# A change to a kernel

A Trainium2 kernel in Tile. Each change is traced through the code before it is run; then its result is given, and at the end why.

## The inputs

From the reference program:

~~~python
D_MODEL = 1024
BATCH = 1
SEQ = 2048
DEPTH = 1
CHUNK = 64
MEM_LEN = 256
FOX_HEADS = 8
FOX_HEAD_DIM = 64
FOX_WIDTH = FOX_HEADS * FOX_HEAD_DIM
POOL_WIDTH = D_MODEL - FOX_WIDTH
POOL_WINDOWS = (2, 4, 8, 16)
POOL_GROUPS = len(POOL_WINDOWS)
POOL_GROUP_DIM = POOL_WIDTH // POOL_GROUPS
IN_COLS = 3 * FOX_WIDTH + POOL_WIDTH + FOX_HEADS
MEM_HEADS = 4
MEM_HEAD_DIM = 128
MEM_WIDTH = MEM_HEADS * MEM_HEAD_DIM
D_FF = ((-(-8 * D_MODEL // 3) + 255) // 256) * 256
Q_BLOCK = 128
EPS = 1e-6
kernel_name = "fox_pool_hybrid_encoder"
_drawn_inputs = setup_inputs
def setup_inputs(seed: int = 0) -> dict:
    key = jax.random.key(seed)
    ks = jax.random.split(key, 24)
    f32 = jnp.float32
    D = D_MODEL
    def nrm(k, shape, fan_in):
        return jax.random.normal(k, shape, f32) * (fan_in ** -0.5)
    def gain(k, shape):
        return 1.0 + 0.05 * jax.random.normal(k, shape, f32)
    return {
        "x": jax.random.normal(ks[0], (BATCH, SEQ, D), f32),
        "mem": jax.random.normal(ks[1], (BATCH, MEM_LEN, D), f32),
        "g_mix": gain(ks[2], (DEPTH, D)),
        "w_in": nrm(ks[3], (DEPTH, D, IN_COLS), D),
        "b_forget": 3.0 + 0.5 * jax.random.normal(ks[4], (DEPTH, FOX_HEADS), f32),
        "g_q_fox": gain(ks[5], (DEPTH, FOX_HEAD_DIM)),
        "g_k_fox": gain(ks[6], (DEPTH, FOX_HEAD_DIM)),
        "w_pool": nrm(ks[7], (DEPTH, POOL_GROUPS, POOL_GROUP_DIM, POOL_GROUP_DIM), POOL_GROUP_DIM),
        "pool_scale": gain(ks[8], (DEPTH, POOL_WIDTH)),
        "w_out": nrm(ks[9], (DEPTH, D, D), D),
        "g_mem_q": gain(ks[10], (DEPTH, D)),
        "g_mem_kv": gain(ks[11], (DEPTH, D)),
        "w_mem_q": nrm(ks[12], (DEPTH, D, MEM_WIDTH), D),
        "w_mem_kv": nrm(ks[13], (DEPTH, D, 2 * MEM_WIDTH), D),
        "g_q_mem": gain(ks[14], (DEPTH, MEM_HEAD_DIM)),
        "g_k_mem": gain(ks[15], (DEPTH, MEM_HEAD_DIM)),
        "w_mem_out": nrm(ks[16], (DEPTH, MEM_WIDTH, D), MEM_WIDTH),
        "g_ffn": gain(ks[17], (DEPTH, D)),
        "w_gate_up": nrm(ks[18], (DEPTH, D, 2 * D_FF), D),
        "w_down": nrm(ks[19], (DEPTH, D_FF, D), D_FF),
    }
def setup_inputs(seed=0):
    import zlib
    import numpy as np
    out = dict(_drawn_inputs(seed))
    spreads = {}
    factors = {'g_q_fox': 6.075,
     'g_k_fox': 5.966,
     'g_mem_q': 8.0,
     'g_mem_kv': 8.0,
     'g_q_mem': 8.0,
     'g_k_mem': 8.0,
     'g_ffn': 8.0}
    for name, (base, spread) in spreads.items():
        noise = np.random.default_rng([zlib.crc32(name.encode()), seed]).standard_normal(out[name].shape)
        drawn = base * np.exp(spread * noise) if base else spread * noise
        out[name] = __import__('jax').numpy.asarray(drawn.astype(out[name].dtype))
    for name, factor in factors.items():
        out[name] = (out[name] * factor).astype(out[name].dtype)
    return out
~~~

## The kernel

This version passes the check below. Parts that the changes do not touch are left out, as marked.

~~~python
from contextlib import ExitStack
import concourse.bass as bass
import concourse.tile as tile
from concourse import mybir
from concourse.masks import make_identity
from concourse._compat import with_exitstack
F32 = mybir.dt.float32
F32R = mybir.dt.float32r
AF = mybir.ActivationFunctionType
ALU = mybir.AluOpType
AX = mybir.AxisListType
PSUM = bass.MemoryType.PSUM
DRAM = bass.MemoryType.DRAM
P = 128
S = 2048
D = 1024
KD = D // P
NT = S // P
H = 8
DH = 64
FOXW = H * DH
POOLW = D - FOXW
NG = 4
MEM = 256
MH = 4
MW = MH * P
# ... lines 27 to 30 left out
QKVF = 3 * FOXW + H
ZB = QKVF // 4
@with_exitstack
def block_kernel(ctx: ExitStack, tc: tile.TileContext, x, xT, memT, cols, rows, w_qkvf, w_p, w_pool, w_out,
                 w_mem_q, w_mem_kv, w_mem_out, w_gu, w_down, g_ffn_row, out):
# ... lines 36 to 38 left out
    act, dve, pool, pe, sp = nc.scalar, nc.vector, nc.gpsimd, nc.tensor, nc.sync
    def opened(stack, name, bufs=1, **kw):
        return stack.enter_context(tc.tile_pool(name=name, bufs=bufs, reuse_waits="tile", **kw))
    def f(ap):
        return ap.bitcast(F32)
    def sub_hi(lo, src, hi, eng=None):
        (eng or dve).tensor_tensor(out=lo, in0=src, in1=f(hi), op=ALU.subtract)
    def mm3(ps, st, mv, first, last, goes_on=False):
        (sh, sl), (mh, ml) = st, mv
# ... lines 48 to 50 left out
    def rsqrt(outp, ms, inv_n=None):
        if inv_n is not None:
            pool.tensor_scalar(out=ms, in0=ms, scalar1=inv_n, scalar2=EPS, op0=ALU.mult, op1=ALU.add)
        else:
            pool.tensor_scalar(out=ms, in0=ms, scalar1=EPS, scalar2=None, op0=ALU.add)
        n = ms.shape[-1]
        pool.tensor_tensor(out=outp, in0=ms, in1=mhalf[:, :n], op=ALU.pow)
    cst = opened(ctx, "cst")
    dr = opened(ctx, "dr", space=DRAM)
# ... lines 60 to 62 left out
    sp.dma_start(rowt[:], rows.partition_broadcast(P))
    g_mix, g_mem_q, g_mem_kv = (colt[:, 8 * i:8 * i + 8] for i in range(3))
    pscale, gq_mem, gk_mem = colt[:, 24:28], colt[:, 28:29], colt[:, 29:30]
    gqf, gkf, bfor = rowt[:, 0:64], rowt[:, 64:128], rowt[:, 128:136]
    pinv = rowt[:, 136:200].rearrange("p (g t) -> p g t", g=NG)
# ... lines 68 to 73 left out
    gffn = cst.tile([P, KD], F32, name="gffn")
    sp.dma_start(gffn[:], g_ffn_row.rearrange("(k p) -> p k", p=P))
    mhalf = cst.tile([P, 16], F32, name="mhalf")
    pool.memset(mhalf[:], -0.5)
    gqs = cst.tile([P, 2, DH], F32, name="gqs")
    dve.tensor_scalar(out=gqs[:, 0, :], in0=gqf, scalar1=-(DH ** -0.5), scalar2=None, op0=ALU.mult)
    dve.tensor_copy(gqs[:, 1, :], gkf)
    gqm = cst.tile([P, 1], F32, name="gqm")
# ... lines 82 to 88 stand in the diff
    mkvd = dr.tile([4, P, 1024], F32, name="mkvd")
    catT = [dr.tile([FOXW, 512], F32, name=f"catT{n}") for n in range(4)]
    poolT = [dr.tile([POOLW, 512], F32, name=f"poolT{n}") for n in range(4)]
    osum = {f"t{n}": dr.tile([P, 4, 512], F32, name=f"wo_t{n}") for n in range(1, 5)}
    h1d = [dr.tile([P, D], F32, name=f"h1d{n}") for n in range(NT)]
    h2d = [dr.tile([P, D], F32, name=f"h2d{n}") for n in range(NT)]
    xTk = xT.rearrange("(k p) t -> p k t", p=P)
    B = 256
    hps = ExitStack()
    hpa = opened(hps, "hpa")
    def slab(n, pl=None, dt=F32):
        n = ("qs", "kh", "kl", "cb")[n]
        return (pl or hpa).tile([P, S], dt, tag=n, name=n, bufs=1)
    pd = [dr.tile([P, NG, 512], F32, name=f"pd{n}") for n in range(4)]
    rstdd = [dr.tile([P, 4], F32, name=f"rstdd{n}") for n in range(4)]
    xstack, lstack = ExitStack(), ExitStack()
    zp = opened(lstack, "zp")
    jp = opened(lstack, "jp")
    xp = opened(xstack, "xp", side="right")
    class Slots:
        def __init__(self, pl, shape, name, n):
            self.pl, self.shape, self.name = pl, shape, name
            self.free = list(range(n))
        def take(self, dt):
            n = self.free.pop(0)
# ... lines 114 to 125 stand in the diff
        while len(xlow) > 4:
            xsl.free.append(xlow.pop(0))
        tiles = []
        for q in qs:
            n, raw = xsl.take(F32)
            sp.dma_start(raw[:], src[:, 2 * q:2 * q + 2, b * B:(b + 1) * B])
            tiles.append((n, raw))
        return tiles
    def x_split(tiles, part=None, qs=range(4)):
        for q in qs:
# ... lines 136 to 138 left out
            if part is not None:
                sq = part.v if q == 0 else zp.tile([P, 4, P], F32, tag="st", name="sq", bufs=4)[:].rearrange("p a c -> p (a c)")
# ... lines 141 to 143 left out
            m, lo = xsl.take(F32R)
            sub_hi(lo[:], raw[:], hi[:])
            xsl.free.append(n)
            xlow.append(m)
            tiles[q] = hi, lo
    def x_part(tiles, k):
        return tuple(t_[:, k % 2] for t_ in tiles[k // 2])
    def x_parts(tiles):
        return tuple(zip(*(x_part(tiles, k) for k in range(KD))))
    def split_gain(hi, lo, raw, gain):
        act.activation(hi, raw, AF.Copy, scale=gain)
        dve.scalar_tensor_tensor(out=lo, in0=raw, scalar=gain, in1=f(hi), op0=ALU.mult, op1=ALU.subtract)
    def split(hi, lo, raw, gain=None, eng=None):
        if gain is None:
            act.copy(hi, raw)
            sub_hi(lo, raw, hi, eng)
        else:
            split_gain(hi, lo, raw, gain)
    tt = lambda o, a_, b_, op, e_=dve: e_.tensor_tensor(out=o, in0=a_, in1=b_, op=op)
    cdr = cd[:].rearrange("(h i) t -> h (i t)", h=H)
    def load_values(h):
# ... lines 165 to 181 stand in the diff
        was = ExitStack()
# ... lines 183 to 191 stand in the diff
        THIRDS = [slice(n * QKVF // 3, (n + 1) * QKVF // 3) for n in range(3)]
        def load_w_in(k):
            if k < KD - 1:
                w_raw[k] = wsl.take(F32)
                sp.dma_start(w_raw[k][1][:], w_qkvf[k * P:(k + 1) * P, :])
            else:
# ... lines 198 to 200 left out
        def split_w_in(k):
            whi[k] = wa.tile([P, QKVF], F32R, tag=f"wh{k}", name=f"wh{k}", bufs=1)
            wlo[k] = wsl.take(F32R)[1]
            if k < KD - 1:
                split(whi[k][:], wlo[k][:], w_raw[k][1][:], g_mix[:, k:k + 1])
                wsl.free.append(w_raw[k][0])
            else:
                for s, cs in zip(w_raw[k], THIRDS):
                    split(whi[k][:, cs], wlo[k][:, cs], s.t[:, :cs.stop - cs.start], g_mix[:, k:k + 1])
                    s.free()
# ... lines 211 to 213 left out
        def split_w_p(k):
            split(wph[k], wpl[k], wp_raw[k].v, g_mix[:, k:k + 1])
            wp_raw[k].free()
        def project_p(hs, ls, zs, ks, gs=range(NG)):
            per = NG // len(zs)
            for k, g in ([(k, g) for k in ks for g in range(NG)] if per == 1 else
                         [(k, g) for g in gs for k in ks]):
                mm3(zs[g // per][:, g % per], (wph[k][:, g * P:(g + 1) * P], wpl[k][:, g * P:(g + 1) * P]),
                    (hs[k], ls[k]), k == 0, k == KD - 1)
        msx2 = small([P, NT, 2], "msx2")
        msx = small([P, NT], "msx")
        rows_in = {}
        def load_rows(i):
            rows_in[i] = [Slot() for _ in range(2)]
            for a, s in enumerate(rows_in[i]):
                sp.dma_start(s.v, x[i * P:(i + 1) * P, a * TB:(a + 1) * TB])
        def square_rows(i):
            for a, s in enumerate(rows_in.pop(i)):
                act.activation(s.v, s.v, AF.Square, scale=1.0 / 32.0, accum_out=msx2[:, i, a:a + 1])
                s.free()
        def row_stats(T):
            qs_ = slice(4 * T, 4 * T + 4)
            tt(msx[:, qs_], msx2[:, qs_, 0], msx2[:, qs_, 1], ALU.add, pool)
            rsqrt(rstd[:, qs_], msx[:, qs_])
            sp.dma_start(rstdd[T][:], rstd[:, qs_])
        NB = S // B
        places = [slab(n, dt=F32R) for n in range(4)]
        for k in range(KD):
            wph[k], wpl[k] = (places[2 * c + k // 4][:, k % 4 * 512:(k % 4 + 1) * 512] for c in range(2))
        def keep_p(b, zs, i):
            st = stage("pst")
            st2 = st[:].rearrange("p a c -> p (a c)").rearrange("p (a c) -> p a c", a=2)
            if len(zs) == NG:
# ... lines 247 to 252 left out
        for q in range(4):
            xt += x_load(0, qs=(q,))
# ... lines 255 to 257 left out
        zs = [zpp.tile([P, 2, B], F32, tag="z", name="zp", bufs=4) for _ in range(NG)]
        for k in range(KD):
            if k % 2 == 0:
                x_split(xt, qs=(k // 2,))
# ... lines 262 to 265 left out
        stores = [keep_p(0, zs, i) for i in range(2)]
        xt = nxt_raw
        for b in range(1, NB):
            hs, ls = x_parts(xt)
            nxt_raw = x_load((b + 1) % NB)
            load_w_in(b)
            for s_ in stores:
                s_()
            zs = [zpp.tile([P, 2, B], F32, tag="z", name="zp", bufs=4) for _ in range(2)]
            if b >= 2:
                load_rows(b - 2)
            project_p(hs, ls, zs, range(KD), (0, 1))
            split_w_in(b - 1)
            x_split(nxt_raw)
            stores = [keep_p(b, zs, 0)]
            project_p(hs, ls, zs, range(KD), (2, 3))
            if b >= 2:
                square_rows(b - 2)
            stores.append(keep_p(b, zs, 1))
            xt = nxt_raw
        split_w_in(NB - 1)
        row_stats(0)
        for s_ in stores:
            s_()
        def project(i, j, hs, ls, ns):
            zps = {n: zpp.tile([P, ZB], F32, tag="z", name="zps", bufs=4) for n in ns}
            ts = slice(j * P, (j + 1) * P)
            for n in ns:
                sl = slice(n * ZB, (n + 1) * ZB)
                for k in range(KD):
                    mm3(zps[n][:], (hs[k][:, ts], ls[k][:, ts]), (whi[k][:, sl], wlo[k][:, sl]), k == 0, k == KD - 1)
            return zps
        def scaled(i, zps):
            z = slab(i % 2)
            for n in zps:
                act.activation(z[:, n * ZB:(n + 1) * ZB], zps[n][:], AF.Copy, scale=rstd[:, i:i + 1])
            return z
        def normed_heads(i, z):
            vq = slab(3)
            vr = vq[:, :1024].bitcast(F32R).rearrange("p (h a d) -> p h a d", h=H, a=2)
            zv = z[:, 1024:1536].rearrange("p (h d) -> p h d", h=H)
            act.copy(vr[:, :, 0, :], zv)
            sub_hi(vr[:, :, 1, :], zv, vr[:, :, 0, :])
            sp.dma_start(vd[:, :, i, :].rearrange("h p c -> p h c"), vq[:, :1024].rearrange("p (h c) -> p h c", h=H))
            dve.tensor_tensor(out=fl[:, :, i], in0=z[:, 1536:1544], in1=bfor, op=ALU.add)
            qn = vq[:, 1024:]
            qf = qn.rearrange("p (h d) -> p h d", d=DH)
            act.activation(qn, z[:, :1024], AF.Square, scale=0.125)
            ms = small([P, 2 * H], "zms", 2)
            dve.tensor_reduce(out=ms[:], in_=qf, axis=AX.X, op=ALU.add)
            rq = small([P, 2 * H], "zrq", 2)
            rsqrt(rq[:], ms[:])
            return z, qn, rq
        def split_heads(z, qn, rq):
            qf = qn.rearrange("p (h d) -> p h d", d=DH)
            qa = qn.rearrange("p (a h d) -> p a h d", a=2, h=H)
            dve.tensor_tensor(out=qf, in0=z[:, :1024].rearrange("p (h d) -> p h d", d=DH),
                              in1=rq[:].unsqueeze(2).to_broadcast([P, 2 * H, DH]), op=ALU.mult)
            dve.tensor_tensor(out=qa, in0=qa, in1=gqs[:].unsqueeze(2).to_broadcast([P, 2, H, DH]),
                               op=ALU.mult)
            zr = slab(2, dt=F32R)[:].rearrange("p (h a d) -> p h a d", h=2 * H, a=2)
            act.copy(zr[:, :, 0, :], qf)
            sub_hi(zr[:, :, 1, :], qf, zr[:, :, 0, :])
            return zr
        def to_heads(i, zr, qs):
            for q in qs:
                st = stage("st")
                tp = tpp.tile([P, 4, P], F32, tag="tp", name="tp", bufs=3)
                for e in range(4):
# ... lines 335 to 341 stand in the diff
            sp.dma_start(raw.v.rearrange("p (g c) -> p g c", g=NG), w_pool.rearrange("g c d -> c g d"))
            wpool.extend(Slot(F32R) for _ in range(2))
            split(wpool[0].v, wpool[1].v, raw.v)
            raw.free()
        def window_load(g, T):
            if g == 0:
                rbs[T] = Slot()
                sp.dma_start(rbs[T].v, rstdd[T].rearrange("t q -> (t q)").partition_broadcast(P))
            s = Slot()
            sp.dma_start(s.t[:, HIS:], pd[T][:, g])
            return s
        quad = lambda v: v.rearrange("p (k c) -> p k c", k=4)
        def window(g, T, s):
            pT = s.t
            tt(quad(pT[:, HIS:]), quad(pT[:, HIS:]), rbs[T].v.rearrange("p (t q) -> p q t", q=4), ALU.mult)
            if g == NG - 1:
                rbs.pop(T).free()
            if T == 0:
                dve.memset(pT[:, :HIS], 0.0)
            else:
                dve.tensor_copy(pT[:, :HIS], tails[g][:])
            if T < NTB - 1:
                dve.tensor_copy(tails[g][:], pT[:, TB:])
            cur = s
            for st in range(g + 1):
                sh = 1 << st
                lead = 2 * sh - 1
                nx = Slot()
                tt(nx.t[:, lead:], cur.t[:, lead:], cur.t[:, lead - sh:HIS + TB - sh], ALU.add)
                if cur is not s:
                    cur.free()
                cur = nx
            if T == 0:
                fix = small([P, HIS], "fix")
                tt(fix[:], cur.t[:, HIS:2 * HIS], pinv[:, g], ALU.mult)
                tt(fix[:], fix[:], pT[:, HIS:2 * HIS], ALU.subtract)
            mixed = pT[:, HIS:]
            dve.scalar_tensor_tensor(out=mixed, in0=cur.t[:, HIS:], scalar=1.0 / (2 << g), in1=mixed,
                                     op0=ALU.mult, op1=ALU.subtract)
            if T == 0:
                dve.tensor_copy(pT[:, HIS:2 * HIS], fix[:])
            cur.free()
            mh, ml = Slot(F32R), Slot(F32R)
            split(mh.v, ml.v, mixed)
            s.free()
            return mh, ml
        def pooled(g, T, mx):
            ps = one_bank()
            gs = slice(g * P, (g + 1) * P)
            mm3(ps[:], (wpool[0].v[:, gs], wpool[1].v[:, gs]), tuple(m.v for m in mx), True, True)
            for m in mx:
                m.free()
            po = Slot()
            def rest():
                act.activation(po.v, ps[:], AF.Copy, scale=pscale[:, g:g + 1])
                pool.dma_start(poolT[T][g * P:(g + 1) * P, :], po.v)
                po.free()
            return rest
        def out_sums_load(n):
            k, cs = n // 2, slice(n % 2 * B, (n % 2 + 1) * B)
            r = [Slot() for _ in range(3)]
            for c in range(2):
                r0 = c * FOXW + k * P
                sp.dma_start(r[c].v.rearrange("p (a c) -> p a c", a=2),
                             w_out[r0:r0 + P, :].rearrange("p (a c) -> p a c", a=2)[:, :, cs])
            return r
        def out_sums(n, r):
            k, cs = n // 2, slice(n % 2 * B, (n % 2 + 1) * B)
            b11, b12 = r[0].v[:, :B], r[0].v[:, B:]
            b21, b22 = r[1].v[:, :B], r[1].v[:, B:]
            t3 = r[2].v[:, :B]
            tt(t3, b22, b12, ALU.subtract)
            tt(b12, b12, b11, ALU.subtract)
            tt(b22, b22, b12, ALU.subtract)
            tt(b21, b21, b22, ALU.subtract)
            for nm, v in (("t3", t3), ("t1", b12), ("t2", b22), ("t4", b21)):
                pool.dma_start(osum[nm][:, k, cs], v)
            for s in r:
                s.free()
        def cumulated():
            HN = H * NT
            sa, sb = Slot(), Slot()
            cp = [sa.t[:, n * HN:(n + 1) * HN] for n in range(4)] + [sb.t[:, :HN]]
            utri, e, mn = cp[:3]
            tots, car = (t_.rearrange("p (h i) -> p h i", h=H) for t_ in cp[3:])
            pool.affine_select(out=utri, in_=ones[:], pattern=[[1, P]], compare_op=ALU.is_ge, fill=0.0, base=0,
                               channel_multiplier=-1)
            pool.memset(cp[4], 0.0)
            yield
            flv = fl[:].rearrange("p h i -> p (h i)")
            dve.tensor_scalar(out=mn, in0=flv, scalar1=0.0, scalar2=None, op0=ALU.min)
            dve.scalar_tensor_tensor(out=e, in0=mn, scalar=2.0, in1=flv, op0=ALU.mult, op1=ALU.subtract)
            act.activation(e, e, AF.Exp)
            act.activation(e, e, AF.Ln, bias=ones[:, 0:1], scale=1.0)
            yield
            dve.tensor_tensor(out=e, in0=mn, in1=e, op=ALU.subtract)
            yield
            tot = one_bank()
            pe.matmul(tot[:, :HN], lhsT=ones[:], rhs=e, start=True, stop=True)
            dve.tensor_copy(cp[3], tot[:, :HN])
            for i in range(1, NT):
                pool.tensor_tensor(out=car[:, :, i:i + 1], in0=car[:, :, i - 1:i], in1=tots[:, :, i - 1:i], op=ALU.add)
            yield
            loc = one_bank()
            pe.matmul(loc[:, :HN], lhsT=utri, rhs=e, start=True, stop=True)
            dve.tensor_tensor(out=e, in0=loc[:, :HN], in1=cp[4], op=ALU.add)
            yield
            ctp = one_bank()
            pe.transpose(ctp[:, :P], e, ident[:])
            dve.tensor_copy(mn, ctp[:, :P])
# ... lines 452 to 476 stand in the diff
                if k == 0:
                    kvb[a, m] = zpp.tile([P, MW], F32, tag="z", name=f"kv{m}{a}", bufs=4)
# ... lines 479 to 489 stand in the diff
            for j in range(2):
# ... lines 491 to 543 stand in the diff
            for c in range(2):
                pe.matmul(ssp[:, m:m + 1], lhsT=mpart.v[:, c * B + m * P:c * B + (m + 1) * P], rhs=ones[:, 0:1], start=c == 0,
# ... lines 546 to 573 stand in the diff
        mks, msk = ([Slot() for _ in range(2)] for _ in range(2))
        heads_of = lambda v: v.rearrange("p (h d) -> p h d", h=MH)
        for m in range(2):
            act.activation(mks[m].v, kvb[0, m][:], AF.Copy, scale=mr[:, m:m + 1])
# ... lines 578 to 584 stand in the diff
        for m in range(2):
            ms = small([P, MH], "mkms", 2)
            dve.tensor_reduce(out=ms[:], in_=heads_of(msk[m].v), axis=AX.X, op=ALU.add)
            rk.append(small([P, MH], "mkr", 2))
            rsqrt(rk[m][:], ms[:], 1.0 / P)
        split_kv(12)
        kv(10)
        split_kv(13)
        kv(11)
        for m in range(2):
            tt(heads_of(mks[m].v), heads_of(mks[m].v), rk[m][:].unsqueeze(2).to_broadcast([P, MH, P]), ALU.mult)
        split_kv(14)
        kv(12)
        split_kv(15)
        kv(13)
        mkv = [kvp.tile([P, 1024], F32R, name=f"mkv{n}") for n in range(4)]
        mkh, mkl = (t_[:].rearrange("p (h m) -> p h m", h=MH) for t_ in mkv[:2])
        mvh, mvl = (t_[:].rearrange("p (m c) -> p m c", m=2) for t_ in mkv[2:])
        for m in range(2):
# ... lines 604 to 606 left out
            ms_ = slice(m * P, (m + 1) * P)
            split_gain(mkh[:, :, ms_], mkl[:, :, ms_], tp[:], gk_mem)
        for n in range(14, 16):
            kv(n)
        for n in range(2):
            pool.dma_start(mkvd[n], f(mkv[n][:]))
        for m in range(2):
# ... lines 614 to 627 stand in the diff
        sp.dma_start(raw, src[i // 4][:, i % 4 * P:(i % 4 + 1) * P].rearrange("(k p) t -> p k t", p=P))
    def load_first_pair():
        v = hp.tile([P, NT, P], F32R, tag="v", name="v", bufs=2)
        raw = [f(v[:, 4 * n:4 * n + 4]) for n in range(2)]
        lo = hp.tile([P, 4, P], F32R, tag="cm", name="x12l", bufs=3)
        hi = hp.tile([P, 4, P], F32R, tag="cm", name="x12h", bufs=3)
# ... lines 634 to 636 left out
        first_pair["x12"] = hi[:], lo[:]
        return raw
    def split_first_pair(raw):
        first_pair["raw"] = [r.rearrange("p k t -> p (k t)") for r in raw]
        for r, nm in zip(raw, ("x11", "x12")):
            hi, lo = first_pair[nm]
            act.copy(hi, r)
# ... lines 644 to 651 stand in the diff
        aps = opened(c0, "aps", space=PSUM)
        due = []
        def later(n, fn):
            due.append([n, fn])
        def tick():
            for e_ in due:
# ... lines 658 to 661 left out
        def score_items(unit):
            h, b = unit["u"]
            qs, kh, kl, cb, v = unit["head"]
            unit["l"] = l = tpool.tile([P, 4, 2], F32, tag="l", name="l", bufs=4)
            pool.memset(l[:], 0.0)
            unit["rows"] = []
            for q in range(4):
# ... lines 669 to 671 left out
                unit["rows"].append(s)
                cm = hp.tile([P, 512], F32, tag="cm", name="cm", bufs=3)
                w_ = (q + 1) * P
                pool.affine_select(out=cm[:, :w_], in_=cb[:, 512 * b:512 * b + w_], pattern=[[-1, w_]],
                                   compare_op=ALU.is_ge, fill=BIG, base=q * P, channel_multiplier=1)
                mx = tpool.tile([P, 5], F32, tag="mx", name="mx", bufs=8)
                for c in range(b + 1):
                    w = min(512, n - 512 * c)
                    wn = max(256, w)
                    cs = slice(512 * c, 512 * c + w)
                    ps = sps.tile([P, 512], F32, tag="s", name="sps", bufs=3)
                    for a, kk in enumerate((kh, kl)):
                        pe.matmul(ps[:, :wn], lhsT=qs[:, i * P:(i + 1) * P], rhs=kk[:, 512 * c:512 * c + wn],
                                  start=(a == 0), stop=(a == 1))
                    dve.tensor_tensor_reduce(out=s[:, cs], in0=ps[:, :w], in1=(cm[:, :w] if c == b else cb[:, cs]),
                                             scale=1.0, scalar=BIG, op0=ALU.add, op1=ALU.min, accum_out=mx[:, c:c + 1])
                    if c == b:
                        ng = mx[:, 4:5] if b else mx[:, 0:1]
                        if b:
                            later(3, lambda mx=mx, ng=ng: dve.tensor_reduce(out=ng, in_=mx[:, :b + 1], axis=AX.X,
                                                                             op=ALU.min))
                        def expo(s=s, l=l, q=q, ng=ng, n=n, g=0):
                            w2 = min(1024, n - 1024 * g)
                            sl = slice(1024 * g, 1024 * g + w2)
# ... lines 696 to 701 left out
        def inverse(unit):
            h, b = unit["u"]
            l = unit["l"]
            li = tpool.tile([P, 4], F32, tag="li", name="li", bufs=8)
# ... lines 706 to 709 left out
        def inverse_back(unit):
            h, b = unit["u"]
            unit["lb"] = lbs = tpool.tile([DH, 512], F32, tag="lbs", name="lbs", bufs=3)
            sp.dma_start(lbs[:], ld[4 * h + b].rearrange("t q -> (t q)").partition_broadcast(DH))
# ... lines 714 to 725 left out
        def value_items(unit):
# ... lines 727 to 732 left out
            def weighted(j, qa, ph, pl):
                for pm in (ph, pl):
# ... lines 735 to 743 left out
            for j in range(nk):
# ... lines 745 to 749 left out
                ph = tpool.tile([P, 512], F32R, tag="ph", name="ph", bufs=5)
                pl = tpool.tile([P, 512], F32R, tag="pl", name="pl", bufs=5)
                if qa < q0:
                    for t_ in (ph, pl):
                        pool.memset(f(t_[:, qa * P:q0 * P]), 0.0)
                sl = slice(q0 * P, 512)
                nchunk[0] += 1
                lag = LAG
                if nchunk[0] % SHARE == 0 and 0 < j < nk - 4:
                    lag += 2
                    pf = tpool.tile([P, 512], F32, tag="pf", name="pf", bufs=2)
                    act.copy(pf[:], tp[:])
                    pool.tensor_tensor(out=ph[:], in0=pf[:], in1=ones[:, 0:1].to_broadcast([P, 512]), op=ALU.mult)
                    sub_hi(pl[:], pf[:], ph[:], pool)
                else:
                    act.copy(ph[:, sl], tp[:, sl])
                    sub_hi(pl[:, sl], tp[:, sl], ph[:, sl])
                wait.append([lag, (j, qa, ph, pl)])
# ... lines 768 to 773 left out
        heads = {0: (*head0, v0)}
        units = [dict(u=(h, b)) for h in range(H) for b in range(NT // 4)]
        def halves(pl):
            t_ = [slab(n, pl, F32R) for n in range(4)]
            return [(t_[n // 4][:, n % 4 * 512:(n % 4 + 1) * 512], t_[2 + n // 4][:, n % 4 * 512:(n % 4 + 1) * 512])
                        for n in range(8)]
        def load_out_quarters():
            parts = halves(hpa)
            for n, (hi, lo) in enumerate(parts):
                ob[("b11", "b21")[n // 4], n % 4] = hi, lo
                def load(n=n, hi=hi, lo=lo):
                    raw = spool.tile([P, 512], F32, tag="s0", name="wor", bufs=4)
                    sp.dma_start(raw[:], w_out[n * P:(n + 1) * P, :512])
                    later(14, lambda: split(hi, lo, raw[:], eng=pool))
                later(4 + 4 * n, load)
        def load_out_sums():
            parts = halves(hpb)
            for c in range(4):
                nm = ("t2", "t1")[c // 2]
                raw = spool.tile([P, 1024], F32, tag="s1", name="wos", bufs=4)
                sp.dma_start(raw[:].rearrange("p (k c) -> p k c", k=2), osum[nm][:, 2 * (c % 2):2 * (c % 2) + 2])
                for n in range(2 * c, 2 * c + 2):
                    ob[nm, n % 4] = hi, lo = parts[n]
                    later(11 + 3 * n, lambda hi=hi, lo=lo, v=raw[:, n % 2 * 512:(n % 2 + 1) * 512]: split(hi, lo, v))
# ... lines 798 to 804 stand in the diff
                elif h + 1 == H and b == 3:
                    load_out_quarters()
                un["head"] = heads[h]
                yield from score_items(un)
            raw = load_first_pair()
            later(9, lambda: split_first_pair(raw))
# ... lines 811 to 814 left out
        with in_order(EN.DVE, EN.Activation, EN.SP):
            sg, vg = all_scores(), all_values()
            lead, more = 0, True
            while True:
                if more and lead < LEAD:
                    n = next(sg, None)
                    more = n is not None
                    lead += more
                else:
                    n = next(vg, None)
                    if n is None:
# ... lines 826 to 830 left out
    def turn(bank, src, n, hi, lo, gain=None):
        for q in range(0, n, 4):
# ... lines 833 to 835 left out
            if gain is None:
                act.copy(hi(q), tp[:])
                sub_hi(lo(q), tp[:], hi(q))
            else:
                act.activation(hi(q), tp[:], AF.Copy, scale=gain)
                dve.scalar_tensor_tensor(out=lo(q), in0=tp[:], scalar=gain, in1=f(hi(q)), op0=ALU.mult,
                                         op1=ALU.subtract)
    FT = 512
    hTd = [dr.tile([KD, P, FT], F32, name=f"hTd{n}") for n in range(S // FT)]
    actd = [[dr.tile([P, FT], F32, name=f"act{t}b{n}") for n in range(S // FT)] for t in range(NF)]
    SLABS = ("s2", "s1", "x11", "x12")
    NK = NF // 2
    wsum = [{f"t{n}": dr.tile([P, FT], F32, name=f"wt{n}k{k}") for n in range(1, 5)} for k in range(NK)]
    act_sum = [[{f"s{n}": dr.tile([P, FT], F32, name=f"as{n}k{k}p{p_}") for n in range(1, 5)} for k in range(NK)]
               for p_ in range(2)]
    late_d = {op: [dr.tile([P, FT], F32, name=f"{op}d{j}") for j in range(4)] for op in ("s3", "s4")}
    ops = {}
    def slab_op(op):
        n = SLABS.index(op)
        hi, lo = (slab(2 * (n % 2) + c, (hpa, hpb)[n // 2], F32R) for c in range(2))
        ops[op] = [(hi[:, j * FT:(j + 1) * FT], lo[:, j * FT:(j + 1) * FT]) for j in range(4)]
    def token_ops(ps_, j, raw, names, eng=dve):
# ... lines 858 to 861 left out
        def put(nm, v):
            if nm in names:
                split(*ops[nm][j], v)
            elif nm in late_d:
# ... lines 866 to 895 left out
        raw = pl.tile([P, KD, 2, P], F32, tag=tag, name="graw", bufs=2 if tag == "v" else 1)
# ... lines 897 to 944 left out
    def tile_place(i, pl):
        h1s[i] = (f(pair_place(7)[:]).rearrange("p a c -> p (a c)") if i % 6 == 2 else
                  pl.tile([P, D], F32, tag=f"h1{i % 6}", name="h1", bufs=1)[:])
# ... lines 948 to 958 left out
    def transposed(src, n, hi, lo, gain=None, bank=tp_bank):
# ... lines 960 to 1131 left out
    with mstack, ExitStack() as c0:
# ... lines 1133 to 1141 left out
        def weights_tm(pm, pTh, pTl, j):
            ts = slice(j * P, (j + 1) * P)
# ... lines 1144 to 1158 left out
        def mem_out(i, h1, mo, a):
            ts = slice((i % 2) * P, (i % 2 + 1) * P)
            as_ = slice(a * 512, (a + 1) * 512)
# ... lines 1162 to 1188 left out
        with in_order(EN.SP):
            pts, mod, wm = {}, {}, {}
# ... lines 1191 to 1193 left out
            for n in range(2, NT + 1):
# ... lines 1195 to 1215 left out
                if 0 <= i < NT:
                    if i % 2 == 0:
                        pts[i // 2] = [ptp.tile([P, MH, 2, B], F32R, tag=t, name=t, bufs=1) for t in ("pTh", "pTl")]
# ... lines 1219 to 1235 left out
                        wm[h, a] = hi, lo = [w4.tile([P, 512], F32R, name=f"wm{h}{a}{c}") for c in "hl"]
# ... lines 1237 to 1250 left out
            head = weight_ops(head_raw)
# ... lines 1252 to 1254 left out
    with hps, ExitStack() as c0:
# ... lines 1256 to 1316 left out
        def gate_up(ps_, between, follow, head, turned=0):
# ... lines 1318 to 1372 left out
        def down(ps_, between):
# ... lines 1374 to 1377 left out
            as_ = lambda nm: lambda k: act_sum[ps_][k][nm][:]
# ... lines 1379 to 1384 left out
            for n, (xs, wsrc, banks, begins, to) in enumerate(products):
# ... lines 1386 to 1399 left out
                def take(j, fresh):
                    o = outs[to][j]
                    dve.tensor_tensor(out=o, in0=ps[j], in1=o, op=ALU.add)
                    if not fresh or to == "21":
                        rows_, cs = place(j)
                        pool.dma_start(out[rows_, cs], o)
# ... lines 1406 to 1487 left out
def kernel(**inputs):
# ... lines 1489 to 1492 left out
    for name, a in _laid_out(inputs).items():
        arrays[f"in_{name}_dram"] = a
        args.append(nc.dram_tensor(f"in_{name}_dram", a.shape, mybir.dt.from_np(a.dtype), kind="ExternalInput").ap())
    args.append(nc.dram_tensor("out_0_dram", (S, D), F32, kind="ExternalOutput").ap())
# ... lines 1497 to 1500 left out
~~~

## The check

Each version is built for the chip and then run in the instruction-level simulator with its race detector on. The run must end, and the outputs must be finite and agree with the reference within bounds. A version can fail by a data race, a semaphore race, a deadlock, NaN or inf, wrong values, a read of memory that it has not written, or a refusal by the build. The simulator fills memory that was never written with NaN and refuses most reads of bytes that still belong to an earlier tile. Tile gives a tile its slot at its first write; tiles of one tag take their slots in the order in which the code first writes them, while other ready work may be reordered; a deadlock over slots is found when the kernel is built.

## Change 1, to the kernel above

~~~diff
--- before.py
+++ after.py
@@ -82,7 +82,7 @@
     dve.tensor_scalar(out=gqm[:], in0=gq_mem, scalar1=P ** -0.5, scalar2=None, op0=ALU.mult)
     rstd = cst.tile([P, NT], F32, name="rstd")
     fl = cst.tile([P, H, NT], F32, name="fl")
-    qkT = [dr.tile([4, P, S], F32, name=f"qkT{n}") for n in range(2 * H // 4)]
+    qkT = [[dr.tile([4, P, 512], F32, name=f"qkT{n}t{t}") for t in range(4)] for n in range(2 * H // 4)]
     vd = dr.tile([H, P, NT, P], F32, name="vd")
     cd = dr.tile([P, P], F32, name="cd")
     ld = [dr.tile([P, 4], F32, name=f"ld{n}") for n in range(4 * H)]
@@ -114,12 +114,14 @@
             return n, self.pl.tile(self.shape, dt, tag=f"{self.name}{n}", name=f"{self.name}{n}", bufs=1)
     HIS, TB, NTB = 16, 512, 4
     jsl = Slots(jp, [P, TB + HIS], "jl", 14)
+    jobs_in = [jsl]
     class Slot:
         def __init__(self, dt=F32):
-            self.n, self.t = jsl.take(dt)
+            self.of = jobs_in[0]
+            self.n, self.t = self.of.take(dt)
             self.v = self.t[:, :TB]
         def free(self):
-            jsl.free.append(self.n)
+            self.of.free.append(self.n)
     xsl = Slots(xp, [P, 2, B], "xl", 9)
     xlow = []
     def x_load(b, src=xTk, qs=range(4)):
@@ -165,17 +167,23 @@
         v = hp.tile([P, NT, P], F32R, tag="v", name="v", bufs=2)
         sp.dma_start(f(v[:]), vd[h])
         return v
-    def load_head(h, pl, queue=sp):
+    def load_head_part(h, head, n):
+        qs, kh, kl, cb = head
+        m, ts = h % 4, slice(512 * n, 512 * (n + 1))
+        sp.dma_start(f(qs[:, ts]), qkT[h // 4][n][m])
+        for a in range(2):
+            as_ = slice(a * DH, (a + 1) * DH)
+            sp.dma_start(f(kh[as_, ts]), qkT[2 + h // 4][n][m, :DH])
+            sp.dma_start(f(kl[as_, ts]), qkT[2 + h // 4][n][m, DH:])
+    def load_gates(h, cb):
+        sp.dma_start(cb[:], cdr[h].partition_broadcast(P))
+    def load_head(h, pl, parts=range(4)):
         qs, kh, kl = (slab(n, pl, F32R) for n in range(3))
         cb = slab(3, pl)
-        for lo, hi in ((0, 512), (512, 1536), (1536, S)) if h == 0 else ((0, S),):
-            ts = slice(lo, hi)
-            queue.dma_start(f(qs[:, ts]), qkT[h // 4][h % 4, :, ts])
-            for a in range(2):
-                as_ = slice(a * DH, (a + 1) * DH)
-                queue.dma_start(f(kh[as_, ts]), qkT[2 + h // 4][h % 4, :DH, ts])
-                queue.dma_start(f(kl[as_, ts]), qkT[2 + h // 4][h % 4, DH:, ts])
-            queue.dma_start(cb[:, ts], cdr[h, ts].partition_broadcast(P))
+        for n in parts:
+            load_head_part(h, (qs, kh, kl, cb), n)
+        if len(parts) == 4:
+            load_gates(h, cb)
         return qs, kh, kl, cb
     head0 = []
     with xstack, in_order(EN.DVE, EN.Activation, EN.Pool, EN.SP):
@@ -183,9 +191,10 @@
         wa = opened(was, "wa", side="right")
         tpp = opened(xstack, "tpp", space=PSUM)
         zpp = opened(xstack, "zpp", space=PSUM)
-        small = lambda shape, tag, bufs=1: zp.tile(shape, F32, tag=tag, name=tag, bufs=bufs)
+        here = [zp]
+        small = lambda shape, tag, bufs=1: here[0].tile(shape, F32, tag=tag, name=tag, bufs=bufs)
         one_bank = lambda: tpp.tile([P, 512], F32, tag="ss", name="ss", bufs=1)
-        stage = lambda name: zp.tile([P, 4, P], F32, tag="st", name=name, bufs=4)
+        stage = lambda name: here[0].tile([P, 4, P], F32, tag="st", name=name, bufs=4 if here[0] is zp else 3)
         whi, wlo, w_raw = [None] * KD, [None] * KD, [None] * KD
         wph, wpl, wp_raw = [None] * KD, [None] * KD, [None] * KD
         wsl = Slots(wa, [P, QKVF], "wl", KD)
@@ -335,7 +344,7 @@
                     pe.transpose(tp[:, e, :].bitcast(F32R),
                                  zr[:, 4 * q + e].rearrange("p a d -> p (a d)"), identr[:])
                 act.copy(st[:], tp[:])
-                sp.dma_start(qkT[q][:, :, i * P:(i + 1) * P].rearrange("h p t -> p h t"), st[:])
+                sp.dma_start(qkT[q][i // 4][:, :, i % 4 * P:(i % 4 + 1) * P].rearrange("h p t -> p h t"), st[:])
         wpool, rbs, tails = [], {}, [small([P, HIS], f"tail{g}") for g in range(NG)]
         def pool_weights():
             raw = Slot()
@@ -452,25 +461,24 @@
             sp.dma_start(cd[:], mn)
             yield
         kvraw, kvw, kvb = {}, {}, {}
-        EARLY = 3
+        EARLY = 8
         def load_kv(n):
             a, k = divmod(n, KD)
             s = Slot() if n < EARLY else None
-            kvraw[n] = v = s.v if s else kvp.tile([P, MW], F32, tag="kr", name="kr", bufs=8)[:]
-            kvraw[n, "s"] = s
-            sp.dma_start(v, w_mem_kv[k * P:(k + 1) * P, a * MW:(a + 1) * MW])
+            kvraw[n] = s, s.v if s else kvp.tile([P, MW], F32, tag="kr", name="kr", bufs=8)[:]
+            sp.dma_start(kvraw[n][1], w_mem_kv[k * P:(k + 1) * P, a * MW:(a + 1) * MW])
         def split_kv(n):
             k = n % KD
-            if n < EARLY:
+            s, raw = kvraw.pop(n)
+            if n < 2:
                 hl = [Slot(F32R) for _ in range(2)]
-                kvw[n] = tuple(s.v for s in hl)
-                kvraw[n, "hl"] = hl
+                kvw[n] = tuple(h_.v for h_ in hl)
             else:
                 t_ = kvp.tile([P, 2, MW], F32R, tag="kw", name="kw", bufs=8)
                 kvw[n] = t_[:, 0], t_[:, 1]
-            split(*kvw[n], kvraw[n], g_mem_kv[:, k:k + 1])
-            if n < EARLY:
-                kvraw[n, "s"].free()
+            split(*kvw[n], raw, g_mem_kv[:, k:k + 1])
+            if s:
+                s.free()
         def kv(n):
             a, k = divmod(n, KD)
             for m in range(2):
@@ -479,11 +487,11 @@
                 mh, ml = x_part(xt, k)
                 ms_ = slice(m * P, (m + 1) * P)
                 mm3(kvb[a, m][:], (mh[:, ms_], ml[:, ms_]), kvw[n], k == 0, k == KD - 1)
-            for s in kvraw.pop((n, "hl"), ()):
-                s.free()
         xt = nxt_raw
-        zr, st_, mx, po, jobs = None, None, None, None, {}
+        zr, st_, mxs, jobs = None, None, [], {}
         pool_weights()
+        sums_at = (0, 1, 2, 3, 4, 9, 10, 11)
+        averages = lambda i: [i] if i < 6 else [2 * i - 6, 2 * i - 5] if i < 8 else [i + 2] if i < 14 else []
         pts = {0: window_load(0, 0)}
         for b in range(NB):
             hs, ls = x_parts(xt)
@@ -491,53 +499,53 @@
                 i = 2 * b + j
                 if j == 0:
                     xt = x_load(b + 1) if b + 1 < NB else x_load(0, memT.rearrange("(k p) m -> p k m", p=P))
-                if i + 1 < NT:
-                    pts[i + 1] = window_load((i + 1) % NG, (i + 1) // NG)
+                for w in averages(i + 1):
+                    pts[w] = window_load(w % NG, w // NG)
                 if i < 10:
                     load_rows(i + 6)
                 if i >= 12:
-                    for n in {12: (0,), 13: (1,), 14: (2,)}.get(i, ()):
+                    for n in {14: range(3), 15: range(3, EARLY)}.get(i, ()):
                         load_kv(n)
-                elif i % 3 != 2:
-                    jobs["sums"] = out_sums_load(i - i // 3 - 0)
+                elif i in sums_at:
+                    jobs["sums"] = out_sums_load(sums_at.index(i))
                 zps = project(i, j, hs, ls, range(1))
                 if i > 1:
                     to_heads(i - 2, zr, (3,))
-                if mx is not None:
-                    po = pooled((i - 1) % NG, (i - 1) // NG, mx)
+                pos = [pooled(w % NG, w // NG, m) for w, m in mxs]
                 zps.update(project(i, j, hs, ls, range(1, 4)))
-                mx = window(i % NG, i // NG, pts.pop(i))
-                if po is not None:
+                mxs = [(w, window(w % NG, w // NG, pts.pop(w))) for w in averages(i)]
+                for po in pos:
                     po()
                 if i < 10:
                     square_rows(i + 6)
-                if i >= 13:
-                    split_kv(i - 13)
                 if i > 0:
                     zr = split_heads(*st_)
+                if i == NT - 1:
+                    split_kv(0)
+                    split_kv(1)
                 if "sums" in jobs:
-                    out_sums(i - i // 3, jobs.pop("sums"))
+                    out_sums(sums_at.index(i), jobs.pop("sums"))
                 if i in (1, 5, 9):
                     row_stats((i + 6) // 4)
                 if i == NT - 1:
                     was.close()
                     kvp = opened(xstack, "kvp", side="right")
-                    for n in range(EARLY, EARLY + 8):
-                        load_kv(n)
                 z = scaled(i, zps)
                 if i > 0:
-                    to_heads(i - 1, zr, range(3))
-                st_ = normed_heads(i, z)
+                    to_heads(i - 1, zr, range(3 if i < NT - 1 else 4))
+                if i < NT - 1:
+                    st_ = normed_heads(i, z)
                 if j == 0:
                     if b + 1 < NB:
                         x_split(xt)
                     else:
                         mpart = Slot()
                         x_split(xt, mpart)
-        cum = cumulated()
-        next(cum)
+        here[0] = kvp
+        jobs_in[0] = Slots(kvp, [P, TB + HIS], "kl", 6)
         kv(0)
-        to_heads(NT - 2, zr, (3,))
+        split_kv(2)
+        split_kv(3)
         kv(1)
         ssp = one_bank()
         for m in range(2):
@@ -546,28 +554,31 @@
                           stop=c == 1)
         mms, mr = small([P, 2], "mms"), small([P, 2], "mr")
         dve.tensor_copy(mms[:], ssp[:, :2])
+        rsqrt(mr[:], mms[:])
+        st_ = normed_heads(NT - 1, z)
+        for n in range(4, EARLY):
+            split_kv(n)
+        lstack.close()
+        hpb = opened(hps, "hpb")
+        hpa, hpb = hpb, hpa
+        for n in range(EARLY, 2 * KD):
+            load_kv(n)
+        head0.extend(load_head(0, hpa, range(3)))
+        cum = cumulated()
+        next(cum)
+        next(cum)
         kv(2)
-        po = pooled(NG - 1, NTB - 1, mx)
-        po()
-        rsqrt(mr[:], mms[:])
-        for n in range(3, 6):
-            split_kv(n)
+        kv(3)
+        split_kv(8)
         next(cum)
-        kv(3)
-        split_kv(6)
+        kv(4)
         zr = split_heads(*st_)
-        for n in range(EARLY + 8, 2 * KD):
-            load_kv(n)
-        kv(4)
         next(cum)
-        split_kv(7)
         kv(5)
-        next(cum)
-        split_kv(8)
+        split_kv(9)
         kv(6)
-        split_kv(9)
+        split_kv(10)
         kv(7)
-        split_kv(10)
         to_heads(NT - 1, zr, range(4))
         next(cum)
         kv(8)
@@ -578,7 +589,8 @@
         for m in range(2):
             act.activation(msk[m].v, mks[m].v, AF.Square)
         next(cum)
-        head0.extend(load_head(0, hpa))
+        load_gates(0, head0[3])
+        load_head_part(0, head0, 3)
         split_kv(11)
         kv(9)
         rk = []
@@ -614,14 +626,12 @@
             split_gain(mvh[:, m], mvl[:, m], kvb[1, m][:], mr[:, m:m + 1])
         for n in range(2, 4):
             pool.dma_start(mkvd[n], f(mkv[n][:]))
-        lstack.close()
         hp = opened(hps, "hp")
         v0 = load_values(0)
     LEAD, LAG = 22, 3
     EX, X2, INV = 7, 2, 2
     BACK, SCALE = 22, 12
     SHARE = 8
-    hpb = opened(hps, "hpb")
     ob, first_pair = {}, {}
     pair_tiles = lambda p_: (8 * (p_ // 4) + p_ % 4, 8 * (p_ // 4) + p_ % 4 + 4)
     def load_part(raw, src, i):
@@ -644,8 +654,8 @@
             sub_hi(lo, r, hi)
             first_pair[nm] = tuple(t_.rearrange("p k t -> p (k t)") for t_ in (hi, lo))
     with ExitStack() as c0:
+        tpool = opened(c0, "tpool")
         spool = opened(c0, "spool")
-        tpool = opened(c0, "tpool")
         tpool.tile([P, 96], F32, name="pad")
         sps = opened(c0, "sps", space=PSUM)
         tps = opened(c0, "tps", space=PSUM)
@@ -798,7 +808,7 @@
         def all_scores():
             for un in units:
                 h, b = un["u"]
-                if b == 1 and h + 1 < H:
+                if b == (1 if h else 2) and h + 1 < H:
                     heads[h + 1] = load_head(h + 1, (hpa, hpb)[(h + 1) % 2])
                 if b == 3 and h + 1 < H:
                     heads[h + 1] += (load_values(h + 1),)
~~~

### Trace

1. Hunks in order:
   - `qkT` becomes 4×4 DRAM tiles of [4, P, 512].
   - `Slot` records its `Slots` owner.
   - `load_head` splits into parts and gates.
   - `small`/`stage` draw from `here[0]`.
   - `to_heads` stores into `qkT[q][i // 4]`.
   - `EARLY` is 8, with kv raw and split slots reworked.
   - The windows follow `averages(i)` and the sums follow `sums_at`.
   - Tile 15's normalisation moves after the loop; `here`/`jobs_in` switch to `kvp` with 6 `kl` slots.
   - `lstack` closes early, `hpb` opens there and is swapped with `hpa`, and head 0 loads in two stages.
   - The later `hpb` opening goes, the `tpool`/`spool` order flips, and head 1's load moves to b == 2.

2. `qkT` indices. For i = 0 the store goes to columns 0:128 of tile 0; for i = 6 to tile 1, columns 256:384; for i = 15 to tile 3, columns 384:512. `load_head_part` reads `qkT[h // 4][n][m]` of shape [P, 512] into `qs[:, ts]`, and 64 rows into each half of `kh` and `kl`. The shapes match. For head 0 the first stage covers parts 0 to 2, which need only tiles 0 to 11, all stored in the loop.

3. Job slots (14 `jl`). Do the doubled windows run out?
   - i = 6: `wpool` 2, windows 6 and 7 2, mix of 5 2, `rbs[1]` 1, loads of 8 and 9 with `rbs[2]` 3, rows 2, total 12. After `pooled` 11, and window 6 peaks at 13. It ends at 12; window 7 frees `rbs[1]` first (11) and peaks at 13.
   - i = 9: 2 + window 11 1 + `rbs[2]` 1 + mix 2 + window 12 and `rbs[3]` 2 + rows 2 + sums 3 = 13. `pooled` leaves 12, the `rbs` release 11, peak 13.
   - i = 3 peaks at 13 as well. The list never empties at these peaks.

4. Window coverage. `averages` gives 0 to 5, then [6, 7], [8, 9], then 10 to 15 for i = 8 to 13. Every window appears once, and window 15 is pooled at i = 14, before `lstack.close()`.

5. Does each window's scale exist when loaded? `window_load` at g == 0 reads `rstdd[T]`, which `row_stats(T)` writes.
   - T = 1: window 4 loads at i = 3, and stats are written at i = 1.
   - T = 2: window 8 loads at i = 6, and stats are written at i = 5.
   - T = 3: `averages(10)` is [12], so `pts[w] = window_load(...)` runs at the top of i = 9. `if i in (1, 5, 9): row_stats((i + 6) // 4)` writes `rstdd[3]` near the end of i = 9, since row 15 is squared only by `square_rows(i + 6)` there. The read precedes the only write in program order, and both DMAs are on `sp` inside `in_order(EN.SP)`. `rstdd[3]` is therefore read unwritten, and `window(12)` would multiply by it. This is a real fault, certain if the kernel is ever run.

6. End of the loop. `normed_heads` is skipped at i = 15, and `zr` there is tile 14's, stored by `range(4)`. `z` keeps tile 15 in old `hpa`'s `kh`. The later `normed_heads(NT - 1, z)` takes `slab(3)` in old `hpa`, before the swap. `kvw[0]`, `kvw[1]` and `mpart` are read by `kv(0)`, `kv(1)` and the `ssp` matmuls before `lstack.close()`. The raw kv slots 2 to 7 are split before it too. These uses all lie ahead of the close.

7. The six `kl` slots: `cumulated` takes 2 when first advanced, and `mks`, `msk` take 4, total 6. Even if none of the first two is returned, the list holds. `st` has three buffers in `kvp`, and `small` tags get fresh tiles there.

8. The swap: `hpa, hpb = hpb, hpa`, then `head0.extend(load_head(0, hpa, range(3)))`. Which pool do later default slabs use? `slab` evaluates `(pl or hpa).tile(...)` at the call. `hpa` is a variable of `block_kernel`, captured by the nested function, so after the swap it names the new pool. `load_head` has there created `qs`, `kh`, `kl` and `cb`, one buffer each, and written the first three.

9. After that comes `zr = split_heads(*st_)` for tile 15. It contains `zr = slab(2, dt=F32R)` with no pool, so it asks for tag `kl` in the new `hpa`, with `bufs=1`. The slot belongs to head 0's `kl`, first written by parts 0 to 2. Writes of one tag keep code order, so `act.copy(zr[:, :, 0, :], qf)` must wait for head 0's `kl` to be released.

10. Can head 0's `kl` be released first? Its release follows all of its accessors. One is `load_head_part(0, head0, 3)`, writing `kl[as_, 1536:2048]`; others are the score matmuls, which come later still. Part 3 reads `qkT[2][3]`, whose last columns are stored by `to_heads(NT - 1, zr, range(4))`, which transposes this very `zr`. So `zr` waits for `kl`, `kl` waits for part 3, and part 3 waits for `zr`. The cycle needs no particular timing. In addition, Activation is in order, so its later copies queue behind the blocked one.

11. Remaining places. Head 1 loads into `(hpa, hpb)[1]`, the old pool, whose `kh` (`z`) and `cb` (`vq`) are finished by then. The `spool`/`tpool` swap alters placement only; no total can be formed from the printed lines. Gates for head 0 are loaded after `cd` is stored in `cumulated`: that is its fifth pause, and five `next(cum)` precede the store's pause, with a sixth before `load_gates`.

12. Weighing. Two faults stand: `rstdd[3]` read before its write, and the slot cycle on `kl` in the swapped `hpa`. The slot cycle holds on every schedule and is found when the kernel is built, before a simulator can meet the unwritten scale. The expected first failure is a deadlock over the `kl` slot, with the unwritten read as the alternative should the order of detection differ.

Verdict before the run: it deadlocks (chance of passing: 3 in 100).

### Result

The version deadlocked.

~~~text
DeadlockException: Deadlock detected!
Tile ss_2875 (needed by I-2876, InstMatmult from kernel.py::48) is waiting for a slot of tag 'ss' (without tag= or offset=, a tile's tag is its name) of pool 'tpp' (bufs=1); all of that tag's slots are held by ss_2870.
Tile jl13_2962 (needed by I-2964, InstTensorTensor from kernel.py::45) is waiting for a slot of tag 'jl13' (without tag= or offset=, a tile's tag is its name) of pool 'jp' (bufs=1); all of that tag's slots are held by jl13_2762.
If the tiles on a line above must be live at the same time, raise bufs= for their tag or give some of them another tag.
  line 1507, in kernel: with tile.TileContext(nc) as tc:
~~~

## Trying a fix

Tag `ss` has one buffer. With two entries in `mxs`, the list `pos` calls `pooled` twice before either `rest` reads its bank. At i = 7, window 7's product, likely `ss_2875`, waits for window 6's bank. Its mix slots are already free in Python, so a later window's `sub_hi` waits for one, `jl13`. The `rest` that empties the first bank follows that split in Activation order, which closes the cycle. `averages` set it off by doubling windows. Each earlier `rest` must run before the next `pooled`; printed PSUM tags `z` 4, `tp` 3 and `ss` 1 leave no bank for a second buffer. Steps 5, 9 and 10 hold too: `rbs` must load after `row_stats(3)`, and tile 15's `zr` belongs in the old pool.

~~~diff
--- before.py
+++ after.py
@@ -326,5 +326,5 @@
             rsqrt(rq[:], ms[:])
             return z, qn, rq
-        def split_heads(z, qn, rq):
+        def split_heads(z, qn, rq, pl=None):
             qf = qn.rearrange("p (h d) -> p h d", d=DH)
             qa = qn.rearrange("p (a h d) -> p a h d", a=2, h=H)
@@ -333,5 +333,5 @@
             dve.tensor_tensor(out=qa, in0=qa, in1=gqs[:].unsqueeze(2).to_broadcast([P, 2, H, DH]),
                                op=ALU.mult)
-            zr = slab(2, dt=F32R)[:].rearrange("p (h a d) -> p h a d", h=2 * H, a=2)
+            zr = slab(2, pl, F32R)[:].rearrange("p (h a d) -> p h a d", h=2 * H, a=2)
             act.copy(zr[:, :, 0, :], qf)
             sub_hi(zr[:, :, 1, :], qf, zr[:, :, 0, :])
@@ -354,7 +354,4 @@
             raw.free()
         def window_load(g, T):
-            if g == 0:
-                rbs[T] = Slot()
-                sp.dma_start(rbs[T].v, rstdd[T].rearrange("t q -> (t q)").partition_broadcast(P))
             s = Slot()
             sp.dma_start(s.t[:, HIS:], pd[T][:, g])
@@ -363,4 +360,7 @@
         def window(g, T, s):
             pT = s.t
+            if g == 0:
+                rbs[T] = Slot()
+                sp.dma_start(rbs[T].v, rstdd[T].rearrange("t q -> (t q)").partition_broadcast(P))
             tt(quad(pT[:, HIS:]), quad(pT[:, HIS:]), rbs[T].v.rearrange("p (t q) -> p q t", q=4), ALU.mult)
             if g == NG - 1:
@@ -512,5 +512,9 @@
                 if i > 1:
                     to_heads(i - 2, zr, (3,))
-                pos = [pooled(w % NG, w // NG, m) for w, m in mxs]
+                pos = []
+                for w, m in mxs:
+                    if pos:
+                        pos.pop()()
+                    pos.append(pooled(w % NG, w // NG, m))
                 zps.update(project(i, j, hs, ls, range(1, 4)))
                 mxs = [(w, window(w % NG, w // NG, pts.pop(w))) for w in averages(i)]
@@ -573,5 +577,5 @@
         next(cum)
         kv(4)
-        zr = split_heads(*st_)
+        zr = split_heads(*st_, hpb)
         next(cum)
         kv(5)
~~~

Each bank is now emptied before the next `pooled` takes it. `rbs[3]` is loaded at i = 10, after `row_stats(3)` at i = 9, and the `jl` peak of the window trips stays at 13 of 14. Tile 15's `zr` takes the old pool's `kl`, which tile 14's transposes release and head 1 needs only later. Two risks remain: SBUF space with `hpb` and `hp` open beside `kvp`, and an order hidden in left-out lines. Neither shows in the printed counts, so a pass is likelier than not. Chance of passing: 77 in 100.

The patched version passed the check.

The run confirms that the patched version builds and ends within the bounds; it was not run on a chip. The patch cures the slot cycle for the check. The hunks for `rbs` and `zr` were not run alone. Given up are the load of `rbs` one trip ahead and, on the trips that pool two windows (i = 7 and 8), the first `rest` behind the projections. Squaring rows one trip earlier, with row 6 squared before the loop and `row_stats(3)` at i = 8, should keep that early load.

## Why change 1 failed

A tile of a one-buffer tag can be written only after the last use of the tile before it, so that use must not be queued on an in-order engine behind work that needs the new tile. The rule comes from the one-buffer tags and the code's `in_order`; the message confirms the two slot waits, not the engine order. The blocked `sub_hi` is on DVE, so the link to Activation is one step longer than the fix text gives: window 9's `act.copy` needs `mixed` from DVE, which is stuck behind window 8's `sub_hi`, and the `rest` comes after that copy on Activation. `m.free()` returns only a number in Python, and the slot stays held until the matmul has read it. Before the change a trip had one `pooled`, and its `po()` was traced before the next trip's.

Two more rules decide the other edits. A DRAM tile must be written before a DMA reads it. A default pool that is looked up at the call follows a rebinding of `hpa`.

On a chip. The build stops while the instructions are being ordered, so no program exists and nothing reaches a chip.

On a chip. The build stops while the instructions are being ordered, so no program exists and nothing reaches a chip.

The trace in hindsight. The outcome was right by a wrong first cause: step 12 expected the deadlock on head 0's `kl`, which the message does not name. Step 3's "The list never empties at these peaks" counts Python's free list correctly, but skipped i = 7 (9 on entry, 12 after its loads) and the single `ss` bank; a number returned there can still be held by an unread tile. Step 11's "fifth pause" is false: the `cd` store precedes the sixth `yield`.

Steps 5, 9 and 10 hold by the code: the unwritten `rstdd[3]` and the `kl` cycle are further faults, which no run showed. The patched version has neither: it loads `rbs[3]` in `window(12)`, at i = 10, and keeps tile 15's `zr` in the old pool. Its pass does not test either fault by itself.

To carry over. When a loop body that called a helper once now calls it several times, check each one-buffer tag the helper writes: its reader must not sit on an in-order engine behind work that waits, directly or through other tiles, for the next call's tile. Tracing the reader before the next call is one way to ensure this. Slots returned in Python still wait for their last reader.
